# A change to a kernel

A Trainium2 kernel in Tile. Each change is traced through the code before it is run; then its result is given, and at the end why.

## The inputs

From the reference program:

~~~python
D_MODEL = 1024
BATCH = 1
SEQ = 2048
DEPTH = 1
MIX_WIDTH = 2 * D_MODEL
CHUNK = 128
GMLP_WIDTH = MIX_WIDTH // 2
GMLP_HEADS = 8
GMLP_HEAD_DIM = GMLP_WIDTH // GMLP_HEADS
SSD_WIDTH = MIX_WIDTH - GMLP_WIDTH
SSD_HEAD_DIM = 64
SSD_HEADS = SSD_WIDTH // SSD_HEAD_DIM
SSD_GROUPS = 4
HEADS_PER_GROUP = SSD_HEADS // SSD_GROUPS
D_STATE = 128
CONV_WIDTH = 4
CONV_DIM = SSD_WIDTH + 2 * SSD_GROUPS * D_STATE
IN_COLS = 3 * GMLP_WIDTH + SSD_WIDTH + CONV_DIM + SSD_HEADS
SPLITS = (GMLP_WIDTH, 2 * GMLP_WIDTH, 3 * GMLP_WIDTH,
          3 * GMLP_WIDTH + SSD_WIDTH, 3 * GMLP_WIDTH + SSD_WIDTH + CONV_DIM)
EPS = 1e-6
DT_MIN = 1e-3
DT_MAX = 1e-1
kernel_name = "hymba_gmlp_ssd_hybrid"
_first_inputs = setup_inputs
_narrow_inputs = setup_inputs
~~~

The reference program's inputs, by name, type and shape:

~~~text
x: float32 [1, 2048, 1024]
pre_norm_w: float32 [1, 1024]
w_in: float32 [1, 1024, 6160]
gmlp_v_norm_w: float32 [1, 1024]
gmlp_v_norm_b: float32 [1, 1024]
gmlp_ws: float32 [1, 8, 128, 128]
gmlp_bs: float32 [1, 8, 128]
gmlp_norm_w: float32 [1, 1024]
conv_w: float32 [1, 4, 2048]
conv_b: float32 [1, 2048]
dt_bias: float32 [1, 16]
a_log: float32 [1, 16]
d_skip: float32 [1, 16]
ssd_norm_w: float32 [1, 1024]
w_out: float32 [1, 2048, 1024]
post_norm_w: float32 [1, 1024]
~~~

## The kernel

This version passes the check below.

~~~python
from contextlib import ExitStack, nullcontext
import concourse.bass as bass
import concourse.tile as tile
from concourse import mybir
from concourse.masks import make_identity, make_upper_triangular
from concourse._compat import with_exitstack
F32 = mybir.dt.float32
F32R = mybir.dt.float32r
AF = mybir.ActivationFunctionType
ALU = mybir.AluOpType
PSUM = bass.MemoryType.PSUM
DRAM = bass.MemoryType.DRAM
P = 128
T = 512
NB = 4
NT = T // P
DM = 1024
KT = DM // P
NH = 16
NG = 4
HG = NH // NG
HD = 64
GC = HG * HD
WC = 512
EPS = 1e-6
RUN = 1.36
SPACE = 2.5
BEHIND = 5.4
LOOK_A = 2
LOOK_B = 3
PAIRS = ((0, 2), (1, 3))
PRODS = ("P1", "P2", "P6", "P7", "P5", "P3", "P4")
PLAIN_A = {"P1": (0, 0), "P2": (0, 1), "P4": (1, 1)}
PLAIN_B = {"P1": (0, 0), "P2": (1, 0), "P3": (1, 1)}
SETS = (("P1", "P2"), ("P6", "P7"), ("P4",), ("P5", "P3"))
ONES = tuple((m,) for m in ("P1", "P7", "P2", "P6", "P4", "P5", "P3"))
@with_exitstack
def hybrid_kernel(ctx: ExitStack, tc: tile.TileContext, x, x_t, pre_w, w_u, w_o, w_dt,
                  v_w, v_b, ws_t, bs_t, gn_w, conv_w, conv_b, dt_bias, a_log, d_skip, sn_w,
                  post_w, out):
    nc = tc.nc
    const = ctx.enter_context(tc.tile_pool(name="const", bufs=1))
    apool = ctx.enter_context(tc.tile_pool(name="apool", bufs=3))
    bpool = ctx.enter_context(tc.tile_pool(name="bpool", bufs=5))
    rpool = ctx.enter_context(tc.tile_pool(name="rpool", bufs=7))
    gpool = ctx.enter_context(tc.tile_pool(name="gpool", bufs=32))
    qpool = ctx.enter_context(tc.tile_pool(name="qpool", bufs=22))
    sm = ctx.enter_context(tc.tile_pool(name="sm", bufs=2))
    pj = ctx.enter_context(tc.tile_pool(name="pj", bufs=5, space=PSUM))
    ps = ctx.enter_context(tc.tile_pool(name="ps", bufs=3, space=PSUM))
    dram = ctx.enter_context(tc.tile_pool(name="dram", bufs=1, space=DRAM))
    def bank(name):
        return ps.tile([P, T], F32, name=name, tag="ps")
    def gfull(name):
        return gpool.tile([P, 3 + T], F32, name=name, tag="g")
    def gt(name):
        return gfull(name)[:, 0:T]
    def qt(name):
        return qpool.tile([P, GC], F32, name=name, tag="q")
    def rt(name):
        return rpool.tile([P, 2, T], F32, name=name, tag="r")
    hd = [[dram.tile([P, 2, T], F32, name=f"hd{b}_{j}") for j in range(4)] for b in range(NB)]
    a_d = [{(m, j): dram.tile([P, 2, 2, T], F32, name=f"as{p}{m}{j}") for m in PRODS for j in range(2)
            } for p in range(2)]
    s_d = {(p, m, j): dram.tile([P, 2, T], F32, name=f"s{p}{m}{j}") for p in range(2) for m in ("S2", "S3")
           for j in range(4)}
    t3_d = [dram.tile([P, 2, T], F32, name=f"t3{j}") for j in range(4)]
    t_d = {(u, j): dram.tile([P, 2, T], F32, name=f"t{u}{j}") for u in range(7) for j in range(2 if u < 6 else 4)}
    zs_d = [dram.tile([NT, P, DM], F32, name=f"zs{b}") for b in range(NB)]
    v_d = [dram.tile([NT, P, DM], F32, name=f"vd{b}") for b in range(NB)]
    raw_d = [[dram.tile([P, NB * T], F32, name=f"raw{g}_{i}") for i in range(4)] for g in range(NG)]
    y_d = [[dram.tile([P, 2, T], F32, name=f"yd{b}_{j}") for j in range(8)] for b in range(NB)]
    o_d = [[dram.tile([NT, P, WC], F32, name=f"od{b}_{n}") for n in range(2)] for b in range(NB)]
    ident = const.tile([P, P], F32, name="ident")
    make_identity(nc, ident)
    tri = const.tile([P, P], F32, name="tri")
    make_upper_triangular(nc, tri[:, :])
    ones = const.tile([P, P], F32, name="ones")
    nc.vector.memset(ones, 1.0)
    mhalf = const.tile([P, 8], F32, name="mhalf")
    nc.vector.memset(mhalf, -0.5)
    state = [const.tile([P, GC], F32, name=f"state{g % 2}") for g in range(2)]
    pre_c = const.tile([P, KT], F32, name="pre_c")
    y_c = const.tile([P, 16], F32, name="y_c")
    cw = const.tile([P, 16, 4], F32, name="cw")
    cb = const.tile([P, 16], F32, name="cb")
    hvec = const.tile([P, 3, NH], F32, name="hvec")
    na = const.tile([P, NH], F32, name="na")
    wdt = const.tile([P, KT, NH], F32, name="wdt")
    wsT = const.tile([P, 8, P], F32, name="wsT")
    SB = const.tile([P, 8, P], F32, name="SB")
    def setup():
        nc.sync.dma_start(out=cw, in_=conv_w)
        nc.sync.dma_start(out=cb, in_=conv_b)
        yield 60
        nc.sync.dma_start(out=y_c[:, 0:8], in_=gn_w)
        nc.sync.dma_start(out=y_c[:, 8:16], in_=sn_w)
        nc.sync.dma_start(out=wsT, in_=ws_t)
        nc.sync.dma_start(out=SB, in_=v_b.partition_broadcast(P).rearrange("p (h d) -> p h d", h=8))
        bsT = sm.tile([P, 8], F32, name="bsT", bufs=1)
        nc.sync.dma_start(out=bsT, in_=bs_t)
        yield 20
        nc.gpsimd.tensor_tensor(wsT, wsT, tri[:, :].unsqueeze(1).broadcast_to([P, 8, P]), ALU.mult)
        yield 30
        rs_ps = bank("rs_ps")
        for h in range(8):
            nc.tensor.matmul(rs_ps[:, h * 2:h * 2 + 2], lhsT=wsT[:, h, :], rhs=ones[:, 0:2], start=True, stop=True)
        rsum = sm.tile([P, 16], F32, name="rsum", bufs=1)
        nc.vector.tensor_copy(rsum, rs_ps[:, 0:16])
        for h in range(8):
            nc.vector.tensor_scalar(SB[:, h, :], SB[:, h, :], rsum[:, 2 * h:2 * h + 1], bsT[:, h:h + 1],
                                    ALU.mult, ALU.add)
    row_w = {}
    def row_weights(src):
        t = const.tile([P, DM], F32, name="row_w")
        nc.sync.dma_start(out=t, in_=src.partition_broadcast(P))
        return t
    def load(pieces):
        res = []
        for src in pieces:
            t = rt("r")
            nc.sync.dma_start(out=t, in_=src)
            res.append(t)
        return res
    def split(pool, name, t):
        w = pool.tile([P, 2, 2, T], F32R, name=name)
        nc.scalar.activation(w[:, :, 0, :], t, AF.Copy)
        nc.vector.tensor_tensor(w[:, :, 1, :], t, w[:, :, 0, :], ALU.subtract)
        return w
    def mm3(dst, a_hi, a_lo, b_hi, b_lo, first, last):
        nc.tensor.matmul(dst, lhsT=a_hi, rhs=b_hi, start=first, stop=False, skip_group_check=True)
        nc.tensor.matmul(dst, lhsT=a_hi, rhs=b_lo, start=False, stop=False, skip_group_check=True)
        return nc.tensor.matmul(dst, lhsT=a_lo, rhs=b_hi, start=False, stop=last, skip_group_check=True)
    def rsqrt_mean(ss, n, inv, name):
        ms = sm.tile([P, n], F32, name=name + "_ms")
        nc.vector.tensor_scalar(ms, ss, inv, EPS, ALU.mult, ALU.add)
        r = sm.tile([P, n], F32, name=name + "_r")
        nc.gpsimd.tensor_tensor(r, ms, mhalf[:, 0:n], ALU.pow)
        return r
    def rsqrt_mean2(ss, n, inv, name):
        tot = sm.tile([P, n], F32, name=name + "_tot")
        nc.vector.tensor_tensor(tot, ss[:, :, 0], ss[:, :, 1], ALU.add)
        return rsqrt_mean(tot, n, inv, name)
    junk = const.tile([P, WC], mybir.dt.bfloat16, name="junk")
    def sumsq(dst, src, n):
        nc.scalar.activation(junk[:, 0:n], src, AF.Square, accum_out=dst)
    tasks = []
    now = [0.0]
    last = [-9.0]
    step_end = []
    def advance(task):
        with tc.issue_after(step_end[0]) if step_end else nullcontext():
            d = next(task[1], None)
        if d is None:
            tasks.remove(task)
        else:
            task[0] = now[0] + d
    def spawn(gen, delay=0):
        task = [now[0] + delay, gen]
        tasks.append(task)
        if delay == 0:
            advance(task)
        return task
    def run_out(task):
        while task in tasks:
            advance(task)
    def run_tasks():
        due = [t for t in tasks if t[0] <= now[0]]
        if due and now[0] >= last[0] + (SPACE if len(due) == 1 else RUN):
            last[0] = now[0]
            for t in sorted(due, key=lambda t: t[0])[0:1 + len(due) // 4]:
                advance(t)
    stores = []
    def store(dst, src, then=None):
        stores.append((now[0] + BEHIND, dst, src, then))
    def flush(until):
        while stores and stores[0][0] <= until:
            _, dst, src, then = stores.pop(0)
            nc.sync.dma_start(out=dst, in_=src)
            if then:
                then()
    kept = {}
    def prep(b):
        xs = []
        for j in range(4):
            if b:
                halves = [gt("x") for _ in range(2)]
            else:
                t = rt("x")
                halves = [t[:, kk, :] for kk in range(2)]
            for kk in range(2):
                nc.sync.dma_start(out=halves[kk], in_=x_t[b, j, :, kk, :])
            xs += halves
        if b == 0:
            for i, v in enumerate((dt_bias, a_log, d_skip)):
                nc.sync.dma_start(out=hvec[:, i, :], in_=v.partition_broadcast(P))
        else:
            yield 4
        ssp = bank("ss_ps")
        for k in range(KT):
            sq = gt("sq")
            nc.scalar.activation(sq, xs[k], AF.Square)
            for c in range(NT):
                nc.tensor.matmul(ssp[:, 2 * c:2 * c + 2], lhsT=sq[:, c * P:(c + 1) * P], rhs=ones[:, 0:2],
                                 start=k == 0 and c == 0, stop=k == KT - 1 and c == NT - 1, skip_group_check=True)
            if b and k % 4 == 3:
                yield 0
        r = rsqrt_mean(ssp[:, 0:2 * NT].rearrange("p (c i) -> p c i", i=2)[:, :, 0], NT, 1.0 / DM, "x")
        dg = gt("dg").rearrange("p (c n) -> p c n", c=NT)
        nc.vector.tensor_tensor(dg, ident[:, :].unsqueeze(1).broadcast_to([P, NT, P]),
                                r[:, :].unsqueeze(2).broadcast_to([P, NT, P]), ALU.mult)
        if b:
            yield 0
        else:
            nc.scalar.activation(na, hvec[:, 1, :], AF.Exp)
            nc.vector.tensor_scalar(na, na, -1.0, None, ALU.mult)
        rp = bank("r_ps")
        nc.tensor.matmul(rp, lhsT=ones, rhs=dg.rearrange("p c n -> p (c n)"), start=True, stop=True)
        rb = gt("rb")
        nc.vector.tensor_copy(rb, rp)
        dtp = bank("dt_ps")
        for j in range(4):
            for kk in range(2):
                k = 2 * j + kk
                nc.vector.scalar_tensor_tensor(xs[k], xs[k], pre_c[:, k:k + 1], rb, ALU.mult, ALU.mult)
                nc.sync.dma_start(out=hd[b][j][:, kk, :], in_=xs[k])
            if b < 2:
                kept[b, j] = xs[2 * j:2 * j + 2]
            for kk in range(2):
                k = 2 * j + kk
                for c in range(NT):
                    nc.tensor.matmul(dtp[:, c * NH:(c + 1) * NH], lhsT=xs[k][:, c * P:(c + 1) * P], rhs=wdt[:, k, :],
                                     start=k == 0 and c == 0, stop=k == KT - 1 and c == NT - 1, skip_group_check=True)
            if b:
                yield 0
        d = sm.tile([P, NG, NT, HG], F32, name=f"dt{b}", bufs=1)
        bias = hvec[:, 0, :].rearrange("p (g h) -> p g h", g=NG)
        for c in range(NT):
            nc.vector.tensor_tensor(d[:, :, c, :], dtp[:, c * NH:(c + 1) * NH].rearrange("p (g h) -> p g h", g=NG),
                                    bias, ALU.add)
        spawn(dt_chain(b, d), 20)
    dts = {}
    def dt_chain(b, d):
        shp = [P, NG, NT, HG]
        v1 = sm.tile(shp, F32, name="dt_v1", bufs=1)
        v2 = sm.tile(shp, F32, name="dt_v2", bufs=1)
        v3 = sm.tile(shp, F32, name="dt_v3", bufs=1)
        nc.scalar.activation(v1, d, AF.Abs)
        nc.scalar.activation(v1, v1, AF.Exp, scale=-1.0)
        nc.vector.tensor_scalar(v2, v1, 2.0, None, ALU.add)
        nc.vector.reciprocal(v2, v2)
        nc.vector.tensor_tensor(v1, v1, v2, ALU.mult)
        nc.vector.tensor_tensor(v2, v1, v1, ALU.mult)
        nc.vector.tensor_scalar(v3, v2, 1.0 / 17, None, ALU.mult)
        for n in (15, 13, 11, 9, 7, 5, 3):
            nc.vector.scalar_tensor_tensor(v3, v3, 1.0 / n, v2, ALU.add, ALU.mult)
        nc.vector.scalar_tensor_tensor(v3, v3, 1.0, v1, ALU.add, ALU.mult)
        nc.vector.tensor_scalar(v3, v3, 2.0, None, ALU.mult)
        nc.vector.scalar_tensor_tensor(d, d, 0.0, v3, ALU.max, ALU.add)
        da = v1
        na_v = na[:, :].rearrange("p (g h) -> p g h", g=NG)
        for c in range(NT):
            nc.vector.tensor_tensor(da[:, :, c, :], d[:, :, c, :], na_v, ALU.mult)
        yield 9
        n64 = NG * NT * HG
        cps = bank("cs_ps")
        da_f = da[:, :, :, :].rearrange("p g c h -> p (g c h)")
        nc.tensor.matmul(cps[:, 0:n64], lhsT=tri, rhs=da_f, start=True, stop=True)
        nc.tensor.matmul(cps[:, n64:2 * n64], lhsT=ones, rhs=da_f, start=True, stop=True)
        cs = sm.tile([P, n64], F32, name=f"cs{b}", bufs=1)
        nc.vector.tensor_copy(cs, cps[:, 0:n64])
        rest = sm.tile([P, n64], F32, name="rest", bufs=1)
        nc.vector.tensor_tensor(rest, cps[:, n64:2 * n64], cs, ALU.subtract)
        ex = sm.tile([P, 2, n64], F32, name=f"ex{b}", bufs=1)
        nc.scalar.activation(ex[:, :, :].rearrange("p a n -> p (a n)"), cps[:, 0:2 * n64], AF.Exp)
        nc.scalar.activation(rest, rest, AF.Exp)
        dte = sm.tile(shp, F32, name=f"dte{b}", bufs=1)
        nc.vector.tensor_tensor(dte, d, rest[:, :].rearrange("p (g c h) -> p g c h", g=NG, c=NT), ALU.mult)
        yield 0
        tps = bank("cst_ps")
        nc.tensor.transpose(out=tps[0:n64, 0:P], in_=cs, identity=ident)
        rows = qt("rows")[0:n64, 0:P]
        nc.vector.tensor_copy(rows, tps[0:n64, 0:P])
        scr = dram.tile([n64, P], F32, name=f"scr{b}")
        nc.sync.dma_start(out=scr, in_=rows)
        dts[b] = dict(dt=d, dte=dte, cs=cs, ex=ex, scr=scr)
    def hv(t, g, c):
        return t[:, g, c, :].unsqueeze(2).broadcast_to([P, HG, HD])
    def ev(t, i, g, c):
        o = (g * NT + c) * HG
        return t[:, i, o:o + HG].unsqueeze(2).broadcast_to([P, HG, HD])
    def h4(ap):
        return ap.rearrange("p (h d) -> p h d", h=HG)
    raw_in = set()
    zs_in = set()
    class Ssd:
        def __init__(self, b, g):
            self.b, self.g, self.d = b, g, dts.get(b)
            self.raw, self.cv, self.E, self.zs, self.ops, self.xtok, self.y = {}, {}, {}, {}, {}, {}, {}
        def load_raw(self, i):
            b, g = self.b, self.g
            raw = self.raw[i] = gfull("cv_raw")
            if b:
                nc.sync.dma_start(out=raw, in_=raw_d[g][i][:, b * T - 3:(b + 1) * T])
            else:
                nc.vector.memset(raw[:, 0:3], 0.0)
                nc.sync.dma_start(out=raw[:, 3:3 + T], in_=raw_d[g][i][:, 0:T])
        def conv(self, i):
            g = self.g
            ti = (2 * g, 2 * g + 1, 8 + g, 12 + g)[i]
            raw = self.raw.pop(i)
            cv = self.cv[i] = gt("cv_out")
            nc.scalar.activation(cv, raw[:, 0:T], AF.Identity, scale=cw[:, ti, 0:1], bias=cb[:, ti:ti + 1])
            for j in range(1, 4):
                nc.vector.scalar_tensor_tensor(cv, raw[:, j:j + T], cw[:, ti, j:j + 1], cv, ALU.mult, ALU.add)
        def silus(self):
            for i in range(4):
                nc.scalar.activation(self.cv[i], self.cv[i], AF.Silu)
        def load_e(self, c):
            o = (self.g * NT + c) * HG
            E = self.E[c] = gt("E").rearrange("p (h l) -> p h l", h=HG)
            nc.sync.dma_start(out=E, in_=dts[self.b]["scr"][o:o + HG, :].rearrange("h l -> (h l)").partition_broadcast(P)
                              .rearrange("p (h l) -> p h l", h=HG))
        def decay(self, c):
            o = (self.g * NT + c) * HG
            E = self.E[c]
            for h in range(HG):
                nc.scalar.activation(E[:, h, :], E[:, h, :], AF.Relu, scale=-1.0,
                                     bias=dts[self.b]["cs"][:, o + h:o + h + 1])
        def exps(self):
            for c in range(NT):
                nc.scalar.activation(self.E[c], self.E[c], AF.Exp, scale=-1.0)
        def load_z(self, c):
            z = self.zs[c] = qt("zs")
            nc.sync.dma_start(out=z, in_=zs_d[self.b][c, :, self.g * GC:(self.g + 1) * GC])
        def tok_x(self, half):
            tp = bank("xt_tp")
            for i in range(2):
                for cc in range(2):
                    c = 2 * half + cc
                    nc.tensor.transpose(out=tp[:, cc * GC + i * P:cc * GC + (i + 1) * P],
                                        in_=self.cv[i][:, c * P:(c + 1) * P], identity=ident)
            xt = gt("xtok")
            nc.scalar.activation(xt, tp, AF.Copy)
            for cc in range(2):
                self.xtok[2 * half + cc] = xt[:, cc * GC:(cc + 1) * GC]
        def tok_b(self):
            bT, cT = self.cv[2], self.cv[3]
            self.btok = gt("btok")
            tp = bank("bt_tp")
            for c in range(NT):
                nc.tensor.transpose(out=tp[:, c * P:(c + 1) * P], in_=bT[:, c * P:(c + 1) * P], identity=ident)
            nc.scalar.activation(self.btok, tp, AF.Copy)
            cbp = bank("cb_ps")
            for c in range(NT):
                cs = slice(c * P, (c + 1) * P)
                nc.tensor.matmul(cbp[:, cs], lhsT=bT[:, cs], rhs=cT[:, cs], start=True, stop=True)
            self.cbm = gt("cbm").rearrange("p (c n) -> p c n", c=NT)
            nc.vector.tensor_tensor(self.cbm, cbp[:, :].rearrange("p (c n) -> p c n", c=NT),
                                    tri[:, :].unsqueeze(1).broadcast_to([P, NT, P]), ALU.mult)
            self.ss = sm.tile([P, NT], F32, name="s_ss")
        def operands(self, c):
            g, d = self.g, dts[self.b]
            E = self.E[c]
            nc.vector.tensor_tensor(E, E, self.cbm[:, c, :].unsqueeze(1).broadcast_to([P, HG, P]), ALU.mult)
            xc = h4(self.xtok[c])
            xdt = qt("xdt")
            nc.vector.tensor_tensor(h4(xdt[:, :]), xc, hv(d["dt"], g, c), ALU.mult)
            xde = qt("xde")
            nc.gpsimd.tensor_tensor(h4(xde[:, :]), xc, hv(d["dte"], g, c), ALU.mult)
            dsk = hvec[:, 2, g * HG:(g + 1) * HG].unsqueeze(2).broadcast_to([P, HG, HD])
            nc.gpsimd.tensor_tensor(xc, xc, dsk, ALU.mult)
            self.ops[c] = xdt, xde
        def chunk(self, c):
            b, g, d, cT, st = self.b, self.g, dts[self.b], self.cv[3], state[self.g % 2]
            xdt, xde = self.ops.pop(c)
            E = self.E.pop(c)
            first = b == 0 and c == 0
            yps = bank("y_ps")
            for h in range(HG):
                nc.tensor.matmul(yps[:, h * HD:(h + 1) * HD], lhsT=E[:, h, :], rhs=xdt[:, h * HD:(h + 1) * HD],
                                 start=True, stop=True)
            if not first:
                nc.tensor.matmul(yps[:, GC:2 * GC], lhsT=cT[:, c * P:(c + 1) * P], rhs=st, start=True, stop=True)
            sps = bank("st_ps")
            nc.tensor.matmul(sps[:, 0:GC], lhsT=self.btok[:, c * P:(c + 1) * P], rhs=xde, start=True, stop=True)
            if first:
                nc.vector.tensor_copy(st, sps[:, 0:GC])
            else:
                nc.gpsimd.tensor_tensor(h4(st[:, :]), h4(st[:, :]), ev(d["ex"], 1, g, c), ALU.mult)
                nc.vector.tensor_tensor(st, st, sps[:, 0:GC], ALU.add)
            y = self.y[c] = qt("y")
            nc.vector.tensor_tensor(y, yps[:, 0:GC], self.xtok.pop(c), ALU.add)
            if not first:
                yo = qt("yo")
                nc.vector.tensor_tensor(h4(yo[:, :]), h4(yps[:, GC:2 * GC]), ev(d["ex"], 0, g, c), ALU.mult)
                nc.gpsimd.tensor_tensor(y, y, yo, ALU.add)
            nc.gpsimd.tensor_tensor(y, y, self.zs.pop(c), ALU.mult)
            sumsq(self.ss[:, c:c + 1], y, GC)
        def norm(self):
            r = rsqrt_mean(self.ss, NT, 1.0 / GC, "s")
            for c in range(NT):
                nc.scalar.activation(self.y[c], self.y[c], AF.Copy, scale=r[:, c:c + 1])
            self.out = y_tiles(self.b, self.y, 4 + self.g)
    def ssd_stream():
        order = [(b, 2 * u + n) for u in range(2) for n in range(2) for b in range(NB)]
        def ready(b, g):
            return all((bb, g) in raw_in for bb in range(b + 1))
        cur, prev = Ssd(*order[0]), None
        for i in range(4):
            cur.load_raw(i)
            if i % 2:
                yield 5
                cur.conv(i - 1)
                yield 0
                cur.conv(i)
                yield 0
        cur.silus()
        for n in range(len(order) + 1):
            nxt = Ssd(*order[n + 1]) if n + 1 < len(order) else None
            if nxt:
                while not ready(nxt.b, nxt.g):
                    yield 5
            if cur:
                while (cur.b, cur.g // 2) not in zs_in:
                    yield 5
                for c in range(NT):
                    cur.load_e(c)
                cur.tok_x(0)
                yield 0
                cur.tok_x(1)
            yield 0
            if cur:
                cur.tok_b()
                cur.decay(0)
                cur.decay(1)
                yield 0
            if not cur:
                yield 8
                for _ in prev.out:
                    yield 0
                return
            if nxt:
                nxt.load_raw(0)
            cur.load_z(0)
            cur.decay(2)
            cur.decay(3)
            yield 0
            cur.exps()
            cur.load_z(1)
            yield 0
            cur.operands(0)
            yield 0
            for c in range(NT):
                if nxt:
                    nxt.conv(c)
                    if c + 1 < NT:
                        nxt.load_raw(c + 1)
                if prev and c < 2:
                    next(prev.out, None)
                yield 0
                if c + 1 < NT:
                    cur.operands(c + 1)
                cur.chunk(c)
                if c + 2 < NT:
                    cur.load_z(c + 2)
                yield 0
            if nxt:
                nxt.silus()
            cur.norm()
            yield 0
            prev, cur = cur, nxt
    y_in = set()
    def y_tiles(b, yg, j):
        for i in range(2):
            if i:
                yield 0
            tp = bank("y_tp")
            for c in range(NT):
                nc.tensor.transpose(out=tp[:, c * P:(c + 1) * P], in_=yg[c][:, i * P:(i + 1) * P], identity=ident)
            yT = gt("yT")
            nc.scalar.activation(yT, tp, AF.Copy, scale=y_c[:, 2 * j + i:2 * j + i + 1])
            store(y_d[b][j][:, i, :], yT, lambda i=i: y_in.add((b, j, i)))
    v_mv = {}
    vst = [sm.tile([P, NT, 2, 6], F32, name=f"v_st{b}", bufs=1) for b in range(NB)]
    def v_stats(b):
        mv = sm.tile([P, NT, 2], F32, name=f"v_mv{b}", bufs=1)
        for c in range(NT):
            nc.vector.bn_aggr(mv[:, c, :], vst[b][:, c, :, :])
        ms = sm.tile([P, NT], F32, name="v_ms")
        nc.vector.tensor_scalar(ms, mv[:, :, 1], 1.0, EPS, ALU.mult, ALU.add)
        r = sm.tile([P, NT], F32, name=f"v_r{b}", bufs=1)
        nc.gpsimd.tensor_tensor(r, ms, mhalf[:, 0:NT], ALU.pow)
        v_mv[b] = mv, r
        yield 0
    gate = {}
    def spatial(b, hp):
        cols = slice(hp * GC, (hp + 1) * GC)
        mv, r = v_mv[b]
        v = []
        for c in range(NT):
            vc = qt("v")
            nc.sync.dma_start(out=vc, in_=v_d[b][c, :, cols])
            v.append(vc)
        yield 6
        for vc, c in zip(v, range(NT)):
            nc.vector.scalar_tensor_tensor(vc, vc, mv[:, c, 0:1], row_w["v"][:, cols], ALU.subtract, ALU.mult)
            nc.scalar.activation(vc, vc, AF.Copy, scale=r[:, c:c + 1])
        yield 8
        yg = []
        for half in range(2):
            sps = bank("s_ps")
            for cc in range(2):
                c = 2 * half + cc
                for i in range(2):
                    h = 2 * hp + i
                    nc.tensor.matmul(sps[:, cc * 256 + i * P:cc * 256 + (i + 1) * P], lhsT=wsT[:, h, :],
                                     rhs=v[c][:, i * P:(i + 1) * P], start=True, stop=True)
            for cc in range(2):
                y = qt("y")
                nc.vector.tensor_tensor(y, sps[:, cc * 256:(cc + 1) * 256],
                                        SB[:, 2 * hp:2 * hp + 2, :].rearrange("p h d -> p (h d)"), ALU.add)
                yg.append(y)
            if half == 0:
                yield 0
        gate[b, hp] = yg
    spatial_task = {}
    g_ss = {}
    def gate_in(b, hp, c, t):
        if c == 0:
            run_out(spatial_task[b, hp])
            g_ss[b, hp] = sm.tile([P, NT, 2], F32, name="g_ss")
        y, ss = gate[b, hp][c], g_ss[b, hp]
        nc.vector.tensor_tensor(y, y, t[:, 0:GC], ALU.mult)
        sg = qt("sg")
        nc.scalar.activation(sg, t[:, GC:2 * GC], AF.Silu)
        nc.gpsimd.tensor_tensor(y, y, sg, ALU.mult)
        for i in range(2):
            sumsq(ss[:, c, i:i + 1], y[:, i * P:(i + 1) * P], P)
        if c == NT - 1:
            spawn(gate_out(b, hp), 4)
    def gate_out(b, hp):
        yg, ss = gate[b, hp], g_ss[b, hp]
        r = rsqrt_mean(ss[:, :, :].rearrange("p c i -> p (c i)"), NT * 2, 1.0 / P, "g")
        for c in range(NT):
            for i in range(2):
                nc.scalar.activation(yg[c][:, i * P:(i + 1) * P], yg[c][:, i * P:(i + 1) * P], AF.Copy,
                                     scale=r[:, 2 * c + i:2 * c + i + 1])
        yield 14
        yield from y_tiles(b, yg, hp)
    def stage(t, in_psum, func=AF.Copy):
        if not in_psum and func == AF.Copy:
            return t
        s = gt("stage")
        nc.scalar.activation(s, t, func)
        return s
    def use_z(u):
        def f(b, n, c, t, in_psum):
            s = stage(t, in_psum, AF.Silu)
            store(zs_d[b][c, :, n * WC:(n + 1) * WC], s, lambda: c == NT - 1 and zs_in.add((b, n)))
        return f
    def use_xbc(u):
        def f(b, n, i, t, in_psum):
            g = 2 * u + n
            store(raw_d[g][i][:, b * T:(b + 1) * T], stage(t, in_psum), lambda: i == 3 and raw_in.add((b, g)))
        return f
    def use_v(u):
        done = {}
        def f(b, n, c, t, in_psum):
            s = stage(t, in_psum)
            nc.vector.bn_stats(vst[b][:, c, n, :], s)
            store(v_d[b][c, :, n * WC:(n + 1) * WC], s)
            done[b] = done.get(b, 0) + 1
            if done[b] == 2 * NT:
                spawn(v_stats(b))
        return f
    def use_uz(u):
        def f(b, n, c, t, in_psum):
            gate_in(b, 2 * u + n, c, t)
        return f
    oss = {}
    first_half = {}
    def use_o(u):
        def f(b, n, c, t, in_psum):
            if b not in oss:
                oss[b] = sm.tile([P, NT, 2], F32, name=f"o_ss{b}", bufs=1)
            ss = oss[b]
            sumsq(ss[:, c, n:n + 1], t, WC)
            nc.vector.tensor_tensor(t, t, row_w["post"][:, n * WC:(n + 1) * WC], ALU.mult)
            if (b, c) not in first_half:
                first_half[b, c] = n
                store(o_d[b][n][c], t)
                return
            r = rsqrt_mean2(ss[:, c:c + 1, :], 1, 1.0 / DM, "o")
            rows = slice((b * NT + c) * P, (b * NT + c + 1) * P)
            xr, other = waiting.pop((b, c))
            for m, o in ((1 - n, other), (n, t)):
                h = slice(m * WC, (m + 1) * WC)
                nc.vector.scalar_tensor_tensor(xr[m], o, r, xr[m], ALU.mult, ALU.add)
                store(out[rows, h], xr[m])
        return f
    waiting = {}
    def bring(b, c):
        rows = slice((b * NT + c) * P, (b * NT + c + 1) * P)
        n = first_half[b, c]
        other = gt("other")
        nc.sync.dma_start(out=other, in_=o_d[b][n][c])
        xr = [gt("xres") for _ in range(2)]
        for m in range(2):
            nc.sync.dma_start(out=xr[m], in_=x[rows, m * WC:(m + 1) * WC])
        waiting[b, c] = xr, other
    UNITS = [(use_xbc(0), True, SETS, 2), (use_z(0), False, SETS, 2), (use_xbc(1), True, SETS, 2),
             (use_v(0), False, SETS, 2), (use_uz(0), False, SETS, 2), (use_uz(1), False, SETS, 2),
             (use_o(0), False, ONES, 4)]
    def a_piece(u, p, m, k, j):
        b = PAIRS[p][m]
        if u < 6:
            return hd[b][2 * k + j]
        assert all((b, (0 if k else 4) + j, i) in y_in for i in range(2))
        return y_d[b][(0 if k else 4) + j]
    s2_in, s3_in = {}, {}
    def make_a(u, p, name, j):
        piece = lambda m, k: a_piece(u, p, m, k, j)
        tt = nc.vector.tensor_tensor
        if u == 0 and name in ("P1", "P2"):
            yield
            b, i = PAIRS[p][0], 2 * PLAIN_A[name][1] + j
            while (b, i) not in kept:
                advance(preps[b])
            w = apool.tile([P, 2, 2, T], F32R, name="a")
            for kk, h in enumerate(kept.pop((b, i))):
                nc.scalar.activation(w[:, kk, 0, :], h, AF.Copy)
                nc.vector.tensor_tensor(w[:, kk, 1, :], h, w[:, kk, 0, :], ALU.subtract)
            yield w
            return
        if name in PLAIN_A and not 1 < u < 6:
            t, = load([piece(*PLAIN_A[name])])
            yield
            w = split(apool, "a", t)
            if u == 1:
                store(a_d[p][name, j], w[:, :, :, :].bitcast(F32))
            yield w
            return
        if 0 < u < 6:
            yield
            w = apool.tile([P, 2, 2, T], F32R, name="a")
            nc.sync.dma_start(out=w[:, :, :, :].bitcast(F32), in_=a_d[p][name, j][:, :, :, :])
            yield w
            return
        if u == 0:
            yield
        if name == "P6":
            if u == 0:
                t, q, r = load([piece(0, 0), piece(1, 0), piece(1, 1)])
                tt(t, t, q, ALU.subtract)
                s3_in[p, j] = t
                tt(r, r, t, ALU.subtract)
                s2 = s2_in[p, j] = [gt("s2") for _ in range(2)]
                for kk in range(2):
                    nc.gpsimd.tensor_copy(s2[kk], r[:, kk, :])
                t = r
            else:
                q, t = load([piece(1, 1), s_d[p, "S3", j]])
                yield
                tt(t, q, t, ALU.subtract)
                store(s_d[p, "S2", j], t)
        elif name == "P7":
            if u == 0:
                t = s3_in.pop((p, j))
            else:
                t, q = load([piece(0, 0), piece(1, 0)])
                yield
                tt(t, t, q, ALU.subtract)
                store(s_d[p, "S3", j], t)
        elif name == "P5":
            t, q = load([piece(1, 0), piece(1, 1)])
            if u:
                yield
            tt(t, t, q, ALU.add)
        elif u == 0:
            t, = load([piece(0, 1)])
            s2 = s2_in.pop((p, j))
            for kk in range(2):
                tt(t[:, kk, :], t[:, kk, :], s2[kk], ALU.subtract)
        else:
            t, q = load([piece(0, 1), s_d[p, "S2", j]])
            yield
            tt(t, t, q, ALU.subtract)
        w = split(apool, "a", t)
        if u == 0:
            store(a_d[p][name, j], w[:, :, :, :].bitcast(F32))
        yield w
    t3 = {}
    def make_b(u, name, j):
        piece = lambda k, n: w_u[u, k, n, j] if u < 6 else w_o[k, n, j]
        tt = nc.vector.tensor_tensor
        if name in PLAIN_B:
            t, = load([piece(*PLAIN_B[name])])
            yield
        elif name == "P6":
            if u < 6:
                q, t, r = load([piece(0, 1), piece(1, 1), piece(0, 0)])
                yield
                tt(t, t, q, ALU.subtract)
                t3[u, j] = t
            else:
                t, r = load([t3_d[j], piece(0, 0)])
                yield
            tt(r, t, r, ALU.add)
            store(t_d[u, j], r)
            t = r
        elif name == "P7":
            if u < 6:
                yield
                t = t3.pop((u, j))
            else:
                t, q = load([piece(1, 1), piece(0, 1)])
                yield
                tt(t, t, q, ALU.subtract)
                store(t3_d[j], t)
        elif name == "P5":
            t, q = load([piece(0, 1), piece(0, 0)])
            yield
            tt(t, t, q, ALU.subtract)
        else:
            t, q = load([piece(1, 0), t_d[u, j]])
            yield
            tt(t, t, q, ALU.subtract)
        yield split(bpool, "b", t)
    steps = []
    for u, (_, _, sets, nj) in enumerate(UNITS):
        for st in sets:
            for p in range(2):
                for name in st:
                    for j in range(nj):
                        steps.append((u, p, name, j, name == st[0] and j == 0, name == st[-1] and j == nj - 1))
    made_a, made_b = {}, {}
    looked = [0, 0, 0, 0]
    def look_ahead(i):
        def upto(w, n, do):
            while looked[w] < len(steps) and looked[w] <= n:
                do(looked[w], *steps[looked[w]][:4])
                looked[w] += 1
        def load_a(n, u, p, name, j):
            made_a[n] = make_a(u, p, name, j)
            next(made_a[n])
        def load_b(n, u, p, name, j):
            if p == 0:
                made_b[u, name, j] = make_b(u, name, j)
                next(made_b[u, name, j])
        def do_a(n, u, p, name, j):
            made_a[n] = next(made_a[n])
        def do_b(n, u, p, name, j):
            if p == 0:
                made_b[u, name, j] = next(made_b[u, name, j])
        if i == 0:
            upto(0, 0, load_a)
            upto(1, 0, load_b)
        upto(2, i + LOOK_A, lambda *a: (load_a(*a) if looked[0] <= a[0] else None, do_a(*a),
                                        looked.__setitem__(0, max(looked[0], a[0] + 1))))
        upto(3, i + LOOK_B, lambda *a: (load_b(*a) if looked[1] <= a[0] else None, do_b(*a),
                                        looked.__setitem__(1, max(looked[1], a[0] + 1))))
        upto(0, i + LOOK_A + 1, load_a)
        upto(1, i + LOOK_B + 1, load_b)
    live = {}
    def after(u, p, name, c, acc):
        use, _, sets, _ = UNITS[u]
        m1, m2 = PAIRS[p]
        alone = len(sets) == len(PRODS)
        t = live.setdefault((u, p, c), {})
        tt = nc.vector.tensor_tensor
        if name == "P1":
            t["1"] = gt("p1")
            nc.scalar.activation(t["1"], acc, AF.Copy)
        elif name == "P2":
            if alone:
                o = gt("c11")
                tt(o, t["1"], acc, ALU.add)
                use(m1, 0, c, o, False)
            else:
                use(m1, 0, c, acc, True)
        elif name == "P6":
            if alone:
                t["2"] = t["1"]
                tt(t["3"], t["3"], acc, ALU.add)
            else:
                t["2"] = gt("u2")
            tt(t["2"], t["1"], acc, ALU.add)
        elif name == "P7":
            t["3"] = gt("u3") if alone else t["1"]
            tt(t["3"], t["1"], acc, ALU.add)
        elif name == "P5":
            o = t["3"]
            tt(o, t["3"], acc, ALU.add)
            if alone:
                tt(t["2"], t["2"], acc, ALU.add)
            use(m2, 1, c, o, False)
        elif name == "P3":
            tt(t["2"], t["2"], acc, ALU.add)
            use(m1, 1, c, t["2"], False)
        else:
            o = gt("c21")
            tt(o, t["3"], acc, ALU.add)
            use(m2, 0, c, o, False)
    WANTED = ((0, 0, 3), (1, 0, 7), (2, 0, 17), (3, 0, 19), (2, 1, 21), (0, 1, 23), (3, 1, 25), (1, 1, 27))
    nc.sync.dma_start(out=pre_c, in_=pre_w)
    nc.sync.dma_start(out=wdt, in_=w_dt)
    preps = {0: spawn(prep(0))}
    preps[1] = spawn(prep(1))
    spawn(setup(), 3)
    preps[2] = spawn(prep(2), 12)
    preps[3] = spawn(prep(3), 26)
    accs = {}
    for i, (u, p, name, j, first, fin) in enumerate(steps):
        _, channels, _, nj = UNITS[u]
        at = i - 28 * u
        if at == 0:
            if u == 1:
                spawn(ssd_stream(), 4)
            if u == 3:
                row_w["v"] = row_weights(v_w)
            if u == 6:
                row_w["post"] = row_weights(post_w)
        for uu in (4, 5):
            for b, n, w in WANTED:
                if i == uu * 28 + w - 5:
                    spatial_task[b, 2 * (uu - 4) + n] = spawn(spatial(b, 2 * (uu - 4) + n), 1)
        look_ahead(i)
        A, B = made_a.pop(i), made_b[u, name, j]
        for c in range(NT):
            if u == 6 and name in ("P3", "P5") and j == nj - 2:
                bring(PAIRS[p][name == "P5"], c)
            if first:
                accs[c] = pj.tile([P, T], F32, name="acc", tag="pj")
            cs = slice(c * P, (c + 1) * P)
            for kk in range(2):
                a, b_ = A[:, kk], B[:, kk]
                st, en = first and kk == 0, fin and kk == 1
                if channels:
                    m = mm3(accs[c], b_[:, 0, cs], b_[:, 1, cs], a[:, 0, :], a[:, 1, :], st, en)
                else:
                    m = mm3(accs[c], a[:, 0, cs], a[:, 1, cs], b_[:, 0, :], b_[:, 1, :], st, en)
            step_end[:] = [m.ins]
            now[0] += RUN
            if j == nj - 1:
                after(u, p, name, c, accs[c])
            with tc.issue_after(step_end[0]):
                flush(now[0])
            run_tasks()
    assert not tasks
    flush(now[0] + 99)
def layout(inputs):
    import numpy as np
    g = {k: np.asarray(v) for k, v in inputs.items()}
    w, wo = g["w_in"][0], g["w_out"][0]
    u, v, zg, z, xbc, dt = np.split(w, [1024, 2048, 3072, 4096, 6144], axis=1)
    xs, bm, cm = np.split(xbc, [1024, 1536], axis=1)
    uz = [np.concatenate([a, c], axis=1) for a, c in zip(np.split(u, 4, 1), np.split(zg, 4, 1))]
    xb = [np.concatenate(t, axis=1) for t in zip(np.split(xs, 4, 1), np.split(bm, 4, 1), np.split(cm, 4, 1))]
    pair = lambda a, c: np.concatenate([a, c], axis=1)
    units = [pair(xb[0], xb[1]), z, pair(xb[2], xb[3]), v, pair(uz[0], uz[1]), pair(uz[2], uz[3])]
    cut = lambda a: a.reshape(2, -1, 2, P, 2, WC).transpose(0, 4, 1, 3, 2, 5)
    cols = lambda a: a.reshape(-1, P).T
    xt = g["x"][0].reshape(NB, T, 4, 2, P).transpose(0, 2, 4, 3, 1)
    res = dict(
        x=g["x"][0], x_t=xt, pre_w=cols(g["pre_norm_w"][0]), w_u=np.stack([cut(a) for a in units]),
        w_o=cut(np.concatenate([wo[1024:], wo[:1024]])),
        w_dt=dt.reshape(KT, P, NH).transpose(1, 0, 2),
        v_w=g["gmlp_v_norm_w"][0], v_b=g["gmlp_v_norm_b"][0], ws_t=g["gmlp_ws"][0].transpose(2, 0, 1),
        bs_t=g["gmlp_bs"][0].T, gn_w=cols(g["gmlp_norm_w"][0]),
        conv_w=g["conv_w"][0].T.reshape(16, P, 4).transpose(1, 0, 2), conv_b=cols(g["conv_b"][0]),
        dt_bias=g["dt_bias"][0], a_log=g["a_log"][0], d_skip=g["d_skip"][0], sn_w=cols(g["ssd_norm_w"][0]),
        post_w=g["post_norm_w"][0])
    return {k: np.ascontiguousarray(a) for k, a in res.items()}
def kernel(**inputs):
    import concourse.bacc as bacc
    from concourse.bass_utils import run_bass_kernel_spmd
    arrays = layout(inputs)
    nc = bacc.Bacc("TRN2", target_bir_lowering=False, num_devices=1)
    args = {k: nc.dram_tensor(k, a.shape, mybir.dt.from_np(a.dtype), kind="ExternalInput").ap()
            for k, a in arrays.items()}
    args["out"] = nc.dram_tensor("out", arrays["x"].shape, F32, kind="ExternalOutput").ap()
    with tile.TileContext(nc, schedule_with_timeline_sim=True) as tc:
        hybrid_kernel(tc, **args)
    r = run_bass_kernel_spmd(nc, [arrays], core_ids=[0])
    return r.results[0]["out"].reshape(inputs["x"].shape)
~~~

## The check

Each version is built for the chip and then run in the instruction-level simulator with its race detector on. The run must end, and the outputs must be finite and agree with the reference within bounds. A version can fail by a data race, a semaphore race, a deadlock, NaN or inf, wrong values, a read of memory that it has not written, or a refusal by the build. The simulator fills memory that was never written with NaN and refuses most reads of bytes that still belong to an earlier tile. Tile gives a tile its slot at its first write; tiles of one tag take their slots in the order in which the code first writes them, while other ready work may be reordered; a deadlock over slots is found when the kernel is built. The race detector takes semaphore waits and drains, with what follows from them, as order. Queue order serves between TensorE's matmuls and transposes, except in the row-tile case below; on another engine it does not order a compute instruction's write after an earlier compute instruction's read, whatever the distance. It also counts as data races, when nothing orders them, two engines on one PSUM bank and 32-partition quadrant, reads included; two matmuls from different row tiles of one tiling mode into one bank and quadrant; and two Pool instructions in which different Q7 cores both read or both write the same 16 partitions, the cores being counted from each operand's start partition. A wait on an engine's compute instruction covers its earlier compute instructions. Most reads of SBUF or PSUM bytes last written under another tensor's name are refused, padding included.

## Change 1, to the kernel above

~~~diff
--- before.py
+++ after.py
@@ -179,7 +179,7 @@
             nc.sync.dma_start(out=dst, in_=src)
             if then:
                 then()
-    kept = {}
+    kept, h_in = {}, set()
     def prep(b):
         xs = []
         for j in range(4):
@@ -196,15 +196,18 @@
                 nc.sync.dma_start(out=hvec[:, i, :], in_=v.partition_broadcast(P))
         else:
             yield 4
-        ssp = bank("ss_ps")
-        for k in range(KT):
+        total = gt("sq")
+        nc.scalar.activation(total, xs[0], AF.Square)
+        for k in range(1, KT):
             sq = gt("sq")
             nc.scalar.activation(sq, xs[k], AF.Square)
-            for c in range(NT):
-                nc.tensor.matmul(ssp[:, 2 * c:2 * c + 2], lhsT=sq[:, c * P:(c + 1) * P], rhs=ones[:, 0:2],
-                                 start=k == 0 and c == 0, stop=k == KT - 1 and c == NT - 1, skip_group_check=True)
-            if b and k % 4 == 3:
-                yield 0
+            (nc.gpsimd if b else nc.vector).tensor_tensor(total, total, sq, ALU.add)
+        if b:
+            yield 9
+        ssp = bank("ss_ps")
+        for c in range(NT):
+            nc.tensor.matmul(ssp[:, 2 * c:2 * c + 2], lhsT=total[:, c * P:(c + 1) * P], rhs=ones[:, 0:2],
+                             start=True, stop=True)
         r = rsqrt_mean(ssp[:, 0:2 * NT].rearrange("p (c i) -> p c i", i=2)[:, :, 0], NT, 1.0 / DM, "x")
         dg = gt("dg").rearrange("p (c n) -> p c n", c=NT)
         nc.vector.tensor_tensor(dg, ident[:, :].unsqueeze(1).broadcast_to([P, NT, P]),
@@ -224,6 +227,7 @@
                 k = 2 * j + kk
                 nc.vector.scalar_tensor_tensor(xs[k], xs[k], pre_c[:, k:k + 1], rb, ALU.mult, ALU.mult)
                 nc.sync.dma_start(out=hd[b][j][:, kk, :], in_=xs[k])
+            h_in.add((b, j))
             if b < 2:
                 kept[b, j] = xs[2 * j:2 * j + 2]
             for kk in range(2):
@@ -615,6 +619,8 @@
     def a_piece(u, p, m, k, j):
         b = PAIRS[p][m]
         if u < 6:
+            while (b, 2 * k + j) not in h_in:
+                advance(preps[b])
             return hd[b][2 * k + j]
         assert all((b, (0 if k else 4) + j, i) in y_in for i in range(2))
         return y_d[b][(0 if k else 4) + j]
@@ -808,10 +814,14 @@
     preps = {0: spawn(prep(0))}
     preps[1] = spawn(prep(1))
     spawn(setup(), 3)
-    preps[2] = spawn(prep(2), 12)
-    preps[3] = spawn(prep(3), 26)
+    preps[2] = spawn(prep(2), 6)
+    preps[3] = spawn(prep(3), 20)
+    LAST = 3
+    groups = [[i] for i in range(len(steps) - LAST)] + [list(range(len(steps) - LAST, len(steps)))]
     accs = {}
-    for i, (u, p, name, j, first, fin) in enumerate(steps):
+    for group in groups:
+        i = group[0]
+        u, p, name, j = steps[i][:4]
         _, channels, _, nj = UNITS[u]
         at = i - 28 * u
         if at == 0:
@@ -825,28 +835,31 @@
             for b, n, w in WANTED:
                 if i == uu * 28 + w - 5:
                     spatial_task[b, 2 * (uu - 4) + n] = spawn(spatial(b, 2 * (uu - 4) + n), 1)
-        look_ahead(i)
-        A, B = made_a.pop(i), made_b[u, name, j]
+        if u == 6 and name in ("P3", "P5") and any(steps[n][3] == nj - 2 for n in group):
+            for c in range(NT):
+                bring(PAIRS[p][name == "P5"], c)
+        for n in group:
+            look_ahead(n)
+        made = [(made_a.pop(n), made_b[u, name, steps[n][3]], steps[n]) for n in group]
         for c in range(NT):
-            if u == 6 and name in ("P3", "P5") and j == nj - 2:
-                bring(PAIRS[p][name == "P5"], c)
-            if first:
-                accs[c] = pj.tile([P, T], F32, name="acc", tag="pj")
             cs = slice(c * P, (c + 1) * P)
-            for kk in range(2):
-                a, b_ = A[:, kk], B[:, kk]
-                st, en = first and kk == 0, fin and kk == 1
-                if channels:
-                    m = mm3(accs[c], b_[:, 0, cs], b_[:, 1, cs], a[:, 0, :], a[:, 1, :], st, en)
-                else:
-                    m = mm3(accs[c], a[:, 0, cs], a[:, 1, cs], b_[:, 0, :], b_[:, 1, :], st, en)
-            step_end[:] = [m.ins]
-            now[0] += RUN
-            if j == nj - 1:
-                after(u, p, name, c, accs[c])
-            with tc.issue_after(step_end[0]):
-                flush(now[0])
-            run_tasks()
+            for A, B, (_, _, _, j, first, fin) in made:
+                if first:
+                    accs[c] = pj.tile([P, T], F32, name="acc", tag="pj")
+                for kk in range(2):
+                    a, b_ = A[:, kk], B[:, kk]
+                    st, en = first and kk == 0, fin and kk == 1
+                    if channels:
+                        m = mm3(accs[c], b_[:, 0, cs], b_[:, 1, cs], a[:, 0, :], a[:, 1, :], st, en)
+                    else:
+                        m = mm3(accs[c], a[:, 0, cs], a[:, 1, cs], b_[:, 0, :], b_[:, 1, :], st, en)
+                step_end[:] = [m.ins]
+                now[0] += RUN
+                if j == nj - 1:
+                    after(u, p, name, c, accs[c])
+                with tc.issue_after(step_end[0]):
+                    flush(now[0])
+                run_tasks()
     assert not tasks
     flush(now[0] + 99)
 def layout(inputs):
~~~

### Trace

1. The hunks, in order.
   - `h_in` is a new Python set. It owns no memory.
   - `prep`: the squares are summed in a `g` tile named `total`, on Pool for b > 0 and VectorE for b = 0. A `yield 9` follows, then four matmuls into `ssp` (tag `ps`), each `start=True, stop=True`.
   - `h_in.add((b, j))` follows the two `hd[b][j]` stores.
   - `a_piece` advances `preps[b]` until its piece is in `h_in`.
   - Delays for `prep(2)` and `prep(3)` go from 12/26 to 6/20.
   - The last three steps become one group. `bring` is hoisted out of the `c` loop, ahead of `look_ahead`. `c` becomes the outer loop over the group.

2. `total`. `nc.scalar.activation(total, xs[0], AF.Square)` writes all 512 columns before any add reads them. For k=1..7, `sq` is written and then `tensor_tensor(total, total, sq, ALU.add)` runs. All operands are fp32 in SBUF on 128 partitions, so Pool never meets PSUM. In-place adds keep each Q7 core on its own 16 partitions. Tile orders the ScalarE write, the Pool adds and the later PE read. No unwritten byte is met.

3. `ssp`. Does a second `start=True` in one bank harm the earlier columns? By the Trainium skill's PSUM page, `first_mm` clears bits, not data, and these four column pairs never accumulate. c=0 writes columns 0:2 and c=3 writes 6:8, so all eight columns that `rsqrt_mean` views are written. Each column pair is `total^T · ones`, the same sum as before up to fp32 rounding.

4. Forced advance. For `while (b, 2 * k + j) not in h_in: advance(preps[b])`, can `advance` hit a finished generator and fail at `tasks.remove`? A finished prep has added j=0..3, so the loop does not start. `prep(0)` has no yield on its path and is complete at its spawn. `a_piece` is reached from `look_ahead`, never from inside a prep, so no generator re-enters itself. The store to `hd` is coded before the `add`, so each DRAM read follows its write in code order.

5. Task timing in unit 0, with tick n at 1.36n.
   - n=3: setup takes its first part and is next due at 64.1.
   - n=5: prep 1 does its squares and is next due at 15.8.
   - n=7: prep 2 loads x.
   - n=8, `look_ahead(2)`: step 4 needs `kept[1, 0]`, so prep 1 is advanced twice (`ssp`/`dg`, then `rb` and j=0).
   - n=9, 10, 13 and 15: j=1, j=2, j=3, then the end, which spawns chain 1 for 40.4.
   - n=11: prep 2 does its squares.
   - n=16: chain 0, first part. n=17: prep 3 loads x.
   - n=19, 20 and 23: prep 2 does `ssp`, j=0 and j=1.
   - n=24: chain 0, second part. `look_ahead(6)` wants batch 2 pieces 0 and 2, which forces j=2.
   - n=27 and 28: j=3, then the end, spawning chain 2 for 58.1.
   - n=30 to 40: prep 3 runs through, spawning chain 3 for 74.4. Pieces 0 and 2 of batch 3 are in by `look_ahead(10)`.

   The ticks at n=10, 25 and 28 rest on a float equality. A slip moves one tick.

6. Slots of tag `g` (32). Does the earlier x loading pass 32 live tiles at some first write?
   - At n=8: x1 8, x2 8, p1 4, `dg` and `rb` 2, total 22.
   - At n=17: x1 2, x2 8, `total` 1, x3 8, p1 4, and up to 4 `stage` tiles waiting `BEHIND`, total 27.
   - At n=21: x2 8, x3 8, `rb`, `total`, and p1 rising from 4 to 8, at most 26.
   - At n=40: p1 8, u2 4, s2 4 (p=1 adds 4 more), and at most x3 8 with `rb`, 25 to 29. By then prep 3 has in fact given up its x.

   One more transient `sq` still stays under 32.

7. Tag `ps` (3 banks). `dtp` is the one bank held over yields. Prep 1 holds it over n=8 to 15, prep 2 over n=20 to 28 and prep 3 over n=33 to 40. They do not overlap, and every other bank is finished within one advance. `ssp` is now written and read inside a single advance, which holds less than before.

8. One-slot tiles `dt_v1` to `dt_v3`. `da = v1` lives over `yield 9`; if chain b runs its second part before chain b+1 begins, the next write of `dt_v1` follows the old tile's last read in code order.
   - Chain 0: second part at n=24. Chain 1 starts at n=31 (42.2) and does its second part at n=39 (53.0).
   - Chain 2 starts at n=43 (58.5) and does its second part near n=50 (68).
   - Chain 3 is not due before 74.4.

   The narrowest gap is several microseconds against a possible slip of a tick or two. No cycle closes.

9. The last group. Unit 6 ends with P3, p=1, j=0..3, so the group is j=1, 2, 3 and shares `u`, `p`, `name`. `first` is true only at j=0, the preceding lone step, so all four `accs` exist and have been started. Each bank `c` then receives j=1, 2, 3 in order, with `fin` at j=3, kk=1. The rebinding of `j` and `n` in inner loops touches no later use of the outer values.

10. Do the operands fit? `made` holds three A tiles against `apool` bufs=3, and three P3 B tiles against `bpool` bufs=5. `look_ahead(len-3)` with `LOOK_A = 2` already made steps up to len-1 in the old order. The slot of step len-4 is released by matmuls coded earlier, so the third A tile waits only on past work.

11. Hoisted `bring`. It writes 12 `g` tiles at once, but the old j=2 step also held all 12 by its end. At P5 p=0: 8 tiles `t["2"]`, 8 tiles `t["3"]` and 12 make 28. Are pending stores ahead of it? The last `c21` of P4 p=1 is stored at some time X with `BEHIND` 5.4, and the fourth tick of j=0 is X+5.44, so it flushes then. The final group calls `bring` right after j=0, again after X+5.44, so the `xr` tiles of P3 p=0 have their stores issued. Live there: 4 + 12 plus releases under way.

12. Data for `bring`. `first_half[b, c]` and the `o_d` store for P5 come from P4 of the same p, at least four steps earlier; for P3 they come from P2. Both are flushed long before. In the last group `use_o` pops `waiting[(1, c)]` after `bring` has filled all four. `now` advances by the same 12 ticks, so `assert not tasks` sees the same total time. The early tasks end well before unit 1 begins at n=112, so the later order is kept.

13. Weighing. The riskiest new accesses are the earlier x loads in the shared `g` slots and the reads of `hd`. The count of step 6 closes the first, and `while (b, 2 * k + j) not in h_in` closes the second. The one-slot `dt_v1` gap of step 8 has the least margin and still holds. No fault was found, so the forecast is a pass.

Verdict before the run: it passes the check (chance of passing: 88 in 100).

### Result

The version passed the check. It also gave the right result on a Trainium2 chip.

## Why change 1 passed

A near version produced NaN or inf:

~~~text
NonfiniteError: hd2_2_94 has 131072 nan elements, 100%
~~~

From that version to this one:

~~~diff
--- before.py
+++ after.py
@@ -180,5 +180,5 @@
             if then:
                 then()
-    kept = {}
+    kept, h_in = {}, set()
     def prep(b):
         xs = []
@@ -228,4 +228,5 @@
                 nc.vector.scalar_tensor_tensor(xs[k], xs[k], pre_c[:, k:k + 1], rb, ALU.mult, ALU.mult)
                 nc.sync.dma_start(out=hd[b][j][:, kk, :], in_=xs[k])
+            h_in.add((b, j))
             if b < 2:
                 kept[b, j] = xs[2 * j:2 * j + 2]
@@ -619,4 +620,6 @@
         b = PAIRS[p][m]
         if u < 6:
+            while (b, 2 * k + j) not in h_in:
+                advance(preps[b])
             return hd[b][2 * k + j]
         assert all((b, (0 if k else 4) + j, i) in y_in for i in range(2))
@@ -812,6 +815,6 @@
     preps[1] = spawn(prep(1))
     spawn(setup(), 3)
-    preps[2] = spawn(prep(2), 12)
-    preps[3] = spawn(prep(3), 26)
+    preps[2] = spawn(prep(2), 6)
+    preps[3] = spawn(prep(3), 20)
     LAST = 3
     groups = [[i] for i in range(len(steps) - LAST)] + [list(range(len(steps) - LAST, len(steps)))]
~~~

The easiest place to break is the read of `hd` by `make_a`. Tile derives a read-after-write dependency only from a write already traced. A load emitted before prep's store therefore reads unwritten DRAM, which the simulator fills with NaN.

In unit 0, `look_ahead(6)` builds P6 for p=0, j=0 after 24 ticks. It calls `load([piece(0, 0), piece(1, 0), piece(1, 1)])`, where `piece(1, 1)` is `hd[2][2]`.

The near version had delays 12 and 26 and no guard. Recounting its ticks, prep 2 squares at n=14, and `yield 9` holds it until 28.04. It then does `ssp` at n=22 and j=0 at n=23, while prep 3 takes n=24. So `hd[2][0]` was written and `hd[2][2]` was not. The message names exactly that tile, `hd2_2_94`, with all 131072 elements (128·2·512) NaN.

Here `while (b, 2 * k + j) not in h_in:` with `advance(preps[b])` forces the store into the trace first, and `h_in.add((b, j))` follows that store. Delays 6 and 20 only shorten the wait. With them prep 2 has reached j=1 by n=24, so by this count they would not suffice without the guard (not run).

The kernel before the change had no guard either. It had no `yield 9`, so timing alone kept the stores ahead.

The trace in hindsight. Step 4 decided it, with step 5 showing j=2 forced at `look_ahead(6)`; the near version's message confirms that risk.

Step 5 has false ticks. "n=17: prep 3 loads x" is n=18: alone at 23.12, it needs 21.76 + 2.5. Hence "n=19, 20 and 23" is n=20, 21 and 23. Prep 2's end is n=29, not n=28, and chain 2 is due at 59.44, not "58.1". "A slip moves one tick" is also false, and no task runs at n=28: n=10 and n=25 do meet their test by equality, but on consecutive ticks `last[0] + RUN` repeats the addition that formed `now[0]`, so the test holds exactly.

Step 6's "At n=17" is n=18, since x3 is not loaded before. Step 7's "n=20 to 28" is n=21 to 29. Step 8's "n=43 (58.5)" is n=44 (59.84), and its "near n=50 (68)" is n=51 (69.36).

No conclusion changes. The pass settles the slot counts of steps 6 to 8 and 11 for this build.

To carry over. When a producer coroutine gains a delay, recount which DRAM tiles it has stored when each look-ahead load is traced, and check for a guard that forces the store first, since Tile cannot order a read after a write not yet in the code.
